# A change to a kernel

A Trainium2 kernel in raw Bass. Each change is traced through the code before it is run; then its result is given, and at the end why.

## The inputs

From the reference program:

~~~python
D_MODEL = 2048
BATCH = 1
SEQ = 256
DEPTH = 1
GRID_W = 64
CTX_LEN = 256
N_MIXERS = 3
N_MOD = 6
EPS = 1e-6
NEG_INF = -1e30
D_FF = 5632
FFN_CONV = 3
CHUNK = 128
A_WIDTH = 2 * D_MODEL
A_GROUPS = 16
NA_HEADS = 16
NA_HEAD_DIM = D_MODEL // NA_HEADS
NA_KH_MAX = 8
NA_KW = 16
RNN_WIDTH = D_MODEL
RNN_HEADS = 16
RNN_HEAD_DIM = RNN_WIDTH // RNN_HEADS
RNN_CONV = 4
RG_C = 8.0
N_A_LAYERS = (DEPTH + N_MIXERS - 1) // N_MIXERS
N_B_LAYERS = (DEPTH + N_MIXERS - 2) // N_MIXERS
N_C_LAYERS = (DEPTH + N_MIXERS - 3) // N_MIXERS
DEPTH_2 = 2
CHUNK_2 = 64
N_META = 16
ROPE_THETA = 500000.0
NORM_EPS = 1e-5
N_A_LAYERS_2 = DEPTH_2 // 2
N_B_LAYERS_2 = DEPTH_2 - N_A_LAYERS_2
A_HEADS = 8
A_HEAD_DIM = D_MODEL // (2 * A_HEADS)
A_ROT = A_HEAD_DIM // 4
A_QBLOCK = 128
B_HEAD_DIM = 64
B_Q_HEADS = D_MODEL // B_HEAD_DIM
B_KV_HEADS = 4
B_GROUP = B_Q_HEADS // B_KV_HEADS
B_ROT = B_HEAD_DIM // 4
WINDOW = 128
WINDOW_CHUNKS = WINDOW // CHUNK_2
_drawn_inputs = setup_inputs
def setup_inputs(seed=0):
    out = dict(first_inputs(seed))
    for name, value in second_inputs(seed + 1).items():
        if name != "x":
            out[name + "_2"] = value
    return out
def setup_inputs(seed=0):
    import zlib
    import numpy as np
    out = dict(_drawn_inputs(seed))
    spreads = {}
    factors = {'ffn_conv_b': 3.44,
     'a_norm_2': 3.418,
     'a_lambda_q2_2': 3.05,
     'a_subln_2': 6.989,
     'kv_norm_2': 8.0,
     'b_norm_2': 8.0,
     'b_sinks_2': 8.0,
     'final_norm_2': 2.751}
    for name, (base, spread) in spreads.items():
        noise = np.random.default_rng([zlib.crc32(name.encode()), seed]).standard_normal(out[name].shape)
        drawn = base * np.exp(spread * noise) if base else spread * noise
        out[name] = jnp.asarray(drawn.astype(out[name].dtype))
    for name, factor in factors.items():
        out[name] = (out[name] * factor).astype(out[name].dtype)
    return out
~~~

## The kernel

This version passes the check below. Parts that the changes do not touch are left out, as marked.

~~~python
from contextlib import ExitStack
import concourse.bass as bass
from concourse import mybir
F32 = mybir.dt.float32
F32R = mybir.dt.float32r
ALU = mybir.AluOpType
ACT = mybir.ActivationFunctionType
AX = mybir.AxisListType
P = 128
D = 2048
T = 256
NM = 16
L = T + NM
KT = D // P
EPS1, EPS2 = 1e-6, 1e-5
# ... lines 16 to 20 left out
BH = 64
NEG = -1e30
BLK = ((0, 128), (128, 16), (144, 128))
XB = (0, 2)
ITEM_KEYS = ((0, 144), (P, 16), (0, L))
ITEM_BLOCKS = ((0, 1), (1,), (0, 1, 2))
G_IN = 0
# ... lines 28 to 46 left out
PE_MOD = ((6,), (3,), (3,), (3,))
# ... lines 48 to 61 left out
def mod_columns(g, last=True):
# ... lines 63 to 68 left out
def due(t, step, items=True, before=True):
    out = []
    for i, a in enumerate(ITEM_AT):
        if items and a + step == t:
            out.append((i, 1))
        if before and a + step == t + 24:
# ... lines 75 to 78 left out
O_RAW, O_HI, O_LO = BASE, BASE + 32 * KB, BASE + 48 * KB
O_XT = BASE + 64 * KB
O_V = BASE + 98 * KB
O_W = BASE + 130 * KB
O_ACC = BASE + 164 * KB
O_H = BASE + 180 * KB
O_ADA = BASE + 196 * KB
# ... lines 86 to 96 stand in the diff
Z_SPLIT = 768
PART_AT = {"n2": 0, "f": 8, "b": 24, "z": 36}
DG_AT = {"n1": 1, "n2": 2, "a": 3, "b": 4}
A_TURN_AT = [6 * n + 8 + i for n in range(4) for i in range(4)]
F_PART_AT = {10: (0, 0, 64), 16: (1, 1, 64), 17: (0, 2, 80), 22: (2, 3, 64), 23: (1, 4, 80), 28: (3, 5, 64),
# ... lines 102 to 120 left out
    def __init__(self, eng, sem, base=0):
        self.eng, self.sem, self.base, self.n = eng, sem, base, 0
# ... lines 123 to 128 left out
def program(nc, a, out):
    with ExitStack() as ctx:
        sems = {}
        def sem(name):
            if name not in sems:
                sems[name] = ctx.enter_context(nc.semaphore(name))
            return sems[name]
# ... lines 136 to 146 left out
        whi = place("whi", [P, 4, 2, 512], O_HI, F32R)
        wlo = place("wlo", [P, 4, 2, 512], O_LO, F32R)
        xt_ = place("xt_", [P, 2, KT * L], O_XT, F32R)
        xth, xtl = (xt_[:, i, 0:KT * T].rearrange("p (k q) -> p k q", q=T) for i in range(2))
# ... lines 151 to 162 left out
        acc = place("acc", [P, 2, D], O_ACC)
# ... lines 164 to 235 left out
        ident = place("ident", [P, P], O_S)
# ... lines 237 to 241 left out
        st = place("st", [P, 160], O_S + 1920)
        neghalf = place("neghalf", [P, 8], O_S + 2560)
# ... lines 244 to 256 left out
        ps = ctx.enter_context(nc.psum_tensor("ps", [P, 8, 512], F32))
# ... lines 258 to 274 left out
        def _(sp):
            def slab(G, q, w, k, col):
                if not isinstance(G, int) or G > 0:
                    sp.wait_ge(lo_ready, units_before(G) - 8 + 2 * q + 2)
                dst = raw[:, q].rearrange("p u k n -> p (u k) n")
                sp.dma_start(dst, tiles(w)[k][:, :, bass.ds(col, 512)]).then_inc(ld[q], 16)
            def chunk(G, w, k0, col):
# ... lines 282 to 303 left out
            for n in range(20):
                slab(G_IN + 3 + n // 4, n % 4, w_in, n % 4, n // 4 * 512 + (3 * 512 + GW))
                if n % 5 < 4:
# ... lines 307 to 311 left out
                    sp.dma_start(ada2[:, k % 4], ada_w[k * P:k * P + P, 2 * D:3 * D]).then_inc(mod_loaded[k % 4], 16)
# ... lines 313 to 346 left out
        def _(pool):
            pool.memset(ident[:, :], 0.0).then_inc(sem("pool_own"), 1)
            pool.memset(ones[:, :], 1.0).then_inc(sem("const_ready"), 1)
            pool.memset(neghalf[:, :], -0.5).then_inc(sem("pool_own"), 1)
# ... lines 351 to 354 left out
            def acc_start(j, dst, n):
# ... lines 356 to 359 left out
                pool.dma_start(dst[0:1, :], ada_b[:, j * D:(j + 1) * D]).then_inc(sem("acc_started"), 16)
            def stream_ada(j, k0, start=0, end=KT):
                for first, loop in (((0, False), (1, True)) if k0 == 0 and start == 0 else ((start, True),)):
                    def two(k):
                        for half in range(2):
                            if loop:
                                pool.wait_ge(ada_step, 2 * k + 2 * k0 - 1 + half)
                            src = ada_w[bass.ds(k * P, P), j * D + half * 1024:j * D + half * 1024 + 1024]
                            pool.dma_start(ada[:, half], src).then_inc(al[half], 16)
                    if loop:
                        with pool.Fori(first, end) as k:
                            two(k)
                    else:
                        two(first)
            def rsqrt(name, cin, cout, w, scale, eps, parts=P):
                x, y = st[0:parts, cin:cin + w], st[0:parts, cout:cout + w]
                pool.tensor_scalar(x, x, scale, eps, ALU.mult, ALU.add).then_inc(sem("rs1"), 1)
                pool.wait_ge(sem("rs1"), RS1_AT[name])
                pool.tensor_tensor(y, x, neghalf[0:parts, 0:w], ALU.pow).then_inc(sem("rs"), 1)
            pool.wait_ge(sem("ss_n1"), 2)
            rsqrt("n1", 0, 4, 2, 1.0 / D, EPS1)
            pool.wait_ge(mod_turned, mod_columns(3))
            acc_start(2, acc[:, 0], 0)
            acc_start(3, acc[:, 1], 1)
            stream_ada(3, 0, 0, 2)
            pool.wait_ge(sem("ssv_ready"), 1)
            rsqrt("v", 8, 12, 2, 1.0 / GW, EPS1)
            stream_ada(3, 0, 2)
            pool.wait_ge(unit_used, units_before(G_OUT))
            acc_start(4, acc4[:, :], 2)
            stream_ada(4, 16, 0, 3)
# ... lines 391 to 400 stand in the diff
            pool.wait_ge(sem("meta_squared"), 1)
            pool.wait_ge(sem("rs"), RS_AT["f"])
            own = Own(pool, sem("pool_own"), 2)
            rf = st[:, 28:30]
            own(pool.tensor_tensor(st[:, 44:46], rf, rf, ALU.mult))
            own(pool.tensor_tensor(st[:, 32:34], st[:, 32:34], st[:, 44:46], ALU.mult))
            own(pool.tensor_scalar(st[:, 32:35], st[:, 32:35], 1.0 / D, EPS2, ALU.mult, ALU.add))
            own(pool.tensor_tensor(st[:, 36:39], st[:, 32:35], neghalf[:, 0:3], ALU.pow))
            own(pool.tensor_tensor(st[:, 36:38], st[:, 36:38], rf, ALU.mult))
            pool.tensor_scalar(st[:, 40:43], st[:, 36:39], -AH ** -0.5, None, ALU.mult).then_inc(sem("rs"), 1)
            for i in range(ITEMS):
                pool.wait_ge(sem("oss"), i + 1)
                x, y = st[:, 100:101], st[:, 101:102]
                pool.tensor_scalar(x, x, 1.0 / 256, EPS2, ALU.mult, ALU.add).then_inc(sem("ors1"), 1)
                pool.wait_ge(sem("ors1"), i + 1)
                pool.tensor_tensor(y, x, neghalf[:, 0:1], ALU.pow).then_inc(sem("ors"), 1)
# ... lines 417 to 429 left out
                               vb[0:NM, 1, :].rearrange("p (j d) -> p j d", d=BH)).then_inc(sem("kd_ready"), 16)
            for n in range(16):
                pool.wait_ge(sem("b_exp"), 4 * n + 4)
                if n:
# ... lines 434 to 442 stand in the diff
                act.dma_start(dst, src).then_inc(sem(name), 16)
            def cast(G, r, first=False):
                if r % 2 == 0:
                    act.wait_ge(ld[r // 2], G * 16 + 16)
                if not first:
                    act.wait_ge(unit_used, units_before(G) + (r - 3))
                act.activation(whi[:, r % 4], raw[:, r // 2, r % 2], ACT.Copy).then_inc(hi_ready, 1)
            def sums(name, srcs, cin):
                for b, src in enumerate(srcs):
# ... lines 452 to 494 left out
            def v_out(c, par, used=None):
                act.wait_ge(unit_used, c * 8 + 8 if used is None else used)
# ... lines 497 to 513 left out
            for g in range(4):
# ... lines 515 to 517 left out
                for i in range(6):
# ... lines 519 to 521 left out
                    for k in (4 * g + 2 * i, 4 * g + 2 * i + 1) if i < 2 else ():
                        if k > 3:
                            act.wait_ge(sem("nl"), k - 3)
                        elif k % 2 == 0:
                            act.wait_ge(sem("start_copied"), k // 2 + 2)
                        if i:
                            act.activation(n1full[:, k % 4, :], n1t[:, k, :], ACT.Identity, bias=mcol[:, 0, k:k + 1],
                                           scale=acol[:, k:k + 1])
                        act.activation(xth[:, k, :], n1t[:, k, :], ACT.Identity, bias=mcol[:, 0, k:k + 1],
                                       scale=acol[:, k:k + 1]).then_inc(sem("nh"), 1)
# ... lines 532 to 549 left out
            def u_chunk(c, par, first=False, last=False):
                for r in range(8):
# ... lines 552 to 563 left out
                    if r == 6:
                        act.wait_ge(sem("small_turned"), c + 1)
                        act.wait_ge(sem("rs"), RS_AT["v"])
                        for tok in range(2):
                            act.activation(wsc[:, tok].rearrange("p g q -> p (g q)"), ps[:, 6, 0:256], ACT.Copy,
                                           scale=st[:, 12 + tok:13 + tok]).then_inc(sem("turned_copied"), 1)
# ... lines 570 to 619 left out
            def taps(y, x, blk, fsem):
                for n in range(4):
                    act.activation(y[:, n], x[:, n], ACT.Identity, bias=cw[:, 3, bass.ds(blk + n, 1)],
                                   scale=cw[:, 1, bass.ds(blk + n, 1)]).then_inc(sem(fsem), 1)
# ... lines 624 to 727 left out
            def group_act(j, t, before=True):
# ... lines 729 to 737 left out
                if t == 5:
                    act.wait_ge(sem("v_turned"), j)
                    for b in (2, 0, 1):
                        w, r = BLK[b][1], A_SCALE[b]
                        for pair, x in enumerate((vx0, vx1[j % 2])):
                            cp = act.activation(x[0:w, b, :], ps[0:w, 4 + b, pair * 256:pair * 256 + 256], ACT.Copy,
                                                scale=st[0:w, r:r + 1])
# ... lines 745 to 763 left out
            act.wait_ge(sem("rs"), RS_AT["a"])
# ... lines 765 to 767 left out
            def gate_out(g):
                for c in range(4):
                    act.wait_ge(sem("bank_read"), (12 + g) * 4 + (c + 1))
                    act.activation(gth[:, c, :], g2[:, c, :], ACT.Tanh, scale=0.5).then_inc(sem("gth_ready"), 1)
# ... lines 772 to 823 left out
            def pair_out(n, func, dst, done):
                for tok in range(2):
                    if tok == 0:
                        act.wait_ge(sem("pair_done"), n + 1)
# ... lines 828 to 832 left out
            def gate_out(j):
                for b in range(2):
                    act.wait_ge(sem("pair_read"), 2 * j + 8 + b + 1)
                    act.activation(gb1[:, b, :], gb2[:, b, :], ACT.Tanh, scale=0.5).then_inc(sem("gb_ready"), 1)
            for t in range(72):
                for k in B_AGAIN_AT.get(t, ()):
                    act.wait_ge(sem("nt"), TILES0["again"] + k // 2 * 2 + 2)
                    act.activation(token_cols(xmh_, k * L),
                                   ps[:, 6 + k // 2 % 2, k % 2 * T:k % 2 * T + T].rearrange("p (b q) -> p b q", q=P),
                                   ACT.Copy, scale=cols[:, 80 + k:81 + k]).then_inc(sem("nh"), 1)
                if t == 0:
                    act.wait_ge(sem("rs"), RS_AT["b"])
# ... lines 845 to 849 left out
                if t == 7:
                    act.wait_ge(sem("vb_turned"), 1)
                    for b, (c0, w) in enumerate(BLK):
                        bank, col = ((1, 0), (1, 256), (0, 0))[b]
# ... lines 854 to 872 left out
                if t % 8 == 6 and t > 40:
                    j = t // 8 - 5
                    act.wait_ge(sem("gb_prod"), j + 1)
                    act.activation(obh[:, 4 * j:4 * j + 4, :], gb2[:, :, :].rearrange("p b (c q) -> p (b c) q", q=T),
                                   ACT.Copy, scale=0.5).then_inc(sem("obh_ready"), 1)
                cast(*at(G_B, t))
            load(bcastz[:, :], a["final_norm_2"].rearrange("(o n) -> o n", o=1).broadcast_to([P, D]), "bcast_loaded")
# ... lines 880 to 885 left out
            def stored(b):
                act.wait_ge(sem("rs"), RS_AT[f"z{b}"])
                act.wait_ge(sem("premultiplied"), 3)
                act.activation(h[:, b, 0:Z_SPLIT], hz[:, b, 0:Z_SPLIT], ACT.Copy,
                               scale=st[:, 60 + b:61 + b]).then_inc(sem("result_ready"), 1)
# ... lines 891 to 897 stand in the diff
                dve.wait_ge(hi_ready, units_before(G) + (r + 1))
                dve.tensor_tensor(wlo[:, r % 4], raw[:, r // 2, r % 2], whi[:, r % 4].bitcast(F32),
                                  ALU.subtract).then_inc(lo_ready, 1)
            def ada_add(k, kt, half, dst):
                dve.wait_ge(al[half], k * 16 + 16)
                if not isinstance(k, int) or k:
                    dve.wait_ge(ada_step, k * 2 + (half - 1))
                y = dst[:, half * 1024:half * 1024 + 1024]
                dve.scalar_tensor_tensor(out=y, in0=ada[:, half], scalar=ccol[:, bass.ds(kt, 1)], in1=y,
                                         op0=ALU.mult, op1=ALU.add).then_inc(ada_step, 1)
            def total(name, outs, col=64, end=None):
                nb = outs.shape[1]
                dve.wait_ge(sem("part"), PART_AT[name] + 4 * nb if end is None else end)
                dve.tensor_reduce(outs, st[:, col:col + 4 * nb].rearrange("p (n b) -> p b n", b=nb), AX.X,
                                  ALU.add).then_inc(sem("ss_" + ("a" if col == 80 else name)), 1)
            def diagonals(name, cols_widths):
                dve.wait_ge(sem("rs"), RS_AT[name])
# ... lines 915 to 921 left out
            def n2_low(k):
                dve.wait_ge(sem("nh"), TILES0["n2"] + k + 1)
                dve.scalar_tensor_tensor(out=xtl[:, k, :], in0=nrm[:, k, :], scalar=mcol[:, 2, k:k + 1],
                                         in1=xth[:, k, :].bitcast(F32), op0=ALU.add, op1=ALU.subtract)\
                   .then_inc(sem("nl"), 1)
# ... lines 927 to 934 left out
            own = Own(dve, sem("dve_own"))
            def mod_group(g, between):
                n = 0
                for d in range(8):
# ... lines 939 to 941 left out
                    for i in range(2):
# ... lines 943 to 946 left out
                        else:
                            dve.wait_ge(mod_added, mod_adds(g, d) - 2 + i)
                            dve.scalar_tensor_tensor(out=y, in0=mod_slots[mod_slot(g, d)][:, i], scalar=ccol[:, k:k + 1], in1=y,
                                                     op0=ALU.mult, op1=ALU.add).then_inc(mod_added, 1)
# ... lines 951 to 961 left out
            def mod_between(g):
                def between(d):
                    if g == 0 and d == 1:
                        dve.wait_ge(sem("rs"), RS_AT["n1"])
# ... lines 966 to 974 left out
            for g in range(4):
                mod_group(g, mod_between(g))
                if g == 0:
                    dve.wait_ge(sem("start_turned"), 2)
                    own(dve.tensor_copy(bcol[:, :, :].rearrange("p j k -> p (j k)"), ps[:, 0, 130:162]))
                    own(dve.tensor_copy(fcol[:, :], ps[:, 0, 114:130]))
                    own(dve.tensor_copy(cols[:, :], ps[:, 0, 0:114]))
                    dve.tensor_tensor(again[:, :], fcol[:, :], cols[:, C_AN], ALU.mult).then_inc(sem("cols_ready"), 1)
                for u in (6 * g, 6 * g + 1):
                    lo(G_IN + u // 8, u % 8)
                mod_gain(g)
                for i in range(4 if g < 3 else 6):
                    u = 6 * g + i
# ... lines 988 to 997 stand in the diff
                    if i > 1:
                        lo(G_IN + u // 8, u % 8)
            def add2(k):
                dve.wait_ge(mod_loaded[k % 4], ada2_landed(k))
                if k:
                    dve.wait_ge(mod_added, mod_adds(3, 7) + k)
                dve.scalar_tensor_tensor(out=acc[:, 0], in0=ada2[:, k % 4], scalar=ccol[:, k:k + 1], in1=acc[:, 0],
                                         op0=ALU.mult, op1=ALU.add).then_inc(mod_added, 1)
            dve.wait_ge(sem("acc_started"), 16)
            for p in range(40):
                lo(G_IN + 3 + p // 8, p % 8)
# ... lines 1009 to 1034 left out
            def u_chunk(c, first=False):
                for r in range(8):
                    if first and r == 4:
                        dve.wait_ge(sem("ssv"), 16)
                        dve.tensor_reduce(st[:, 8:10], st[:, 64:80].rearrange("p (c t) -> p t c", t=2), AX.X,
                                          ALU.add).then_inc(sem("ssv_ready"), 1)
# ... lines 1041 to 1051 left out
            def residual(n, par, gate, s, base, toks=(0, 1)):
                gy = gy1 if s == "resid" else gy2
                for tok in toks:
# ... lines 1055 to 1061 left out
                    dve.tensor_tensor(hc, hc, y, ALU.add).then_inc(sem(s), 1)
            for n in range(4):
                for t in range(16):
# ... lines 1065 to 1068 left out
                    if n == 0 and t == 12:
                        dve.wait_ge(sem("mred"), 1)
                        dve.tensor_reduce(mcol[:, 2], ps[:, 4:8, :].rearrange("p b (k q) -> p (b k) q", q=P), AX.X,
                                          ALU.add).then_inc(sem("mcol3"), 1)
# ... lines 1073 to 1076 left out
                    if n == 3 and t == 15:
                        dve.wait_ge(sem("mred"), 2)
                        own(dve.tensor_reduce(mcol[:, 3], ps[:, 4:8, :].rearrange("p b (k q) -> p (b k) q", q=P), AX.X,
                                              ALU.add))
                        dve.scalar_tensor_tensor(out=acol[:, :], in0=mcol[:, 3], scalar=1.0, in1=cols[:, C_G1],
                                                 op0=ALU.add, op1=ALU.mult).then_inc(sem("n2_scaled"), 1)
                    if n and t == 3:
# ... lines 1084 to 1086 left out
                            dve.wait_ge(sem("modb_ready"), 4)
                        residual(n - 1, (n - 1) % 2, acc[:, 0], "resid", 0)
                    lo(*at(G_OUT, 16 * n + t))
                    if n == 0 and t == 9:
                        dve.wait_ge(sem("acc_started"), 48)
# ... lines 1092 to 1098 stand in the diff
                        ada_add(32 + i // 2, i // 2, i % 2, acc[:, 1])
            for t in range(3):
                lo(G_FFN[0][0], t)
            sq = st[:, 16:18]
            dve.wait_ge(sem("part"), PART_AT["n2"] + 6)
            own(dve.tensor_reduce(sq, st[:, 64:70].rearrange("p (n b) -> p b n", b=2), AX.X, ALU.add))
            own(dve.tensor_scalar(sq, sq, 1.0 / D, EPS1, ALU.mult, ALU.add))
            dve.wait_ge(unit_used, units_before(G_OUT + 8))
            residual(3, 1, acc[:, 0], "resid", 0)
            dve.wait_ge(sem("part"), PART_AT["n2"] + 8)
            dve.scalar_tensor_tensor(out=sq, in0=st[:, 70:72], scalar=1.0 / D, in1=sq, op0=ALU.mult,
                                     op1=ALU.add).then_inc(sem("ss_n2"), 1)
            lo(G_FFN[0][0], 3)
            dve.wait_ge(sem("rs"), RS_AT["n2"])
# ... lines 1113 to 1116 left out
            def summed(x, bank, lsem, F, done):
                dve.wait_ge(sem(lsem), F + 1)
                dve.tensor_tensor(x[:, :, :], x[:, :, :], ps[:, bank:bank + 4, 0:T], ALU.add).then_inc(sem(done), 1)
            def side_taps(y, x, blk, ysem, F, done):
                dve.wait_ge(sem(ysem), F * 4 + 4)
                for n in range(4):
                    dve.scalar_tensor_tensor(out=y[:, n, 1:T], in0=x[:, n, 0:T - 1],
                                             scalar=cw[:, 0, bass.ds(blk + n, 1)], in1=y[:, n, 1:T],
                                             op0=ALU.mult, op1=ALU.add).then_inc(sem("tap_" + ysem), 1)
# ... lines 1126 to 1146 left out
            def a_in(t):
                if t in GAINED_AT:
                    gained(*GAINED_AT[t])
                if t - 4 in A_TURN_AT:
                    k = A_TURN_AT.index(t - 4)
                    dve.wait_ge(sem("nh"), TILES0["a"] + k + 1)
                    dve.scalar_tensor_tensor(out=token_cols(xml_, k * L), in0=token_cols(ps[:, 4 + k % 3, :], 0),
                                             scalar=again[:, k:k + 1], in1=token_cols(xmh_, k * L).bitcast(F32),
                                             op0=ALU.mult, op1=ALU.subtract).then_inc(sem("nl"), 1)
# ... lines 1156 to 1164 left out
            for p, ((f0, nf), (gu, gd)) in enumerate(zip(FPARTS, G_FFN)):
                def pair(f, first=False):
                    F = f + f0
                    for t in range(16):
                        if first and p and t == 3:
                            dve.wait_ge(unit_used, units_before(gu))
                            residual(3, 1, acc[:, 0], "resid_f", 8 * (p - 1))
# ... lines 1172 to 1178 left out
                            summed(gs, 0, "gs_low", F, "gs_ready")
                        if t == 12:
                            side_taps(yg, gs, F * 4, "yg_ready", F, "yg_done")
                        if first and p == 0:
                            n2_tiles(t)
# ... lines 1184 to 1194 stand in the diff
                for t in range(8 * nf):
                    n, r = t // (2 * nf), t % (2 * nf)
                    if p == 0 and t < 2:
                        ada_add(47, 15, t, acc[:, 1])
# ... lines 1199 to 1214 left out
            def a_setup(t):
# ... lines 1216 to 1231 left out
                if t == 11:
# ... lines 1233 to 1236 left out
                    dve.tensor_scalar(st[0:1, 119:120], st[0:1, 118:119], -0.2, None, ALU.add).then_inc(sem("lam_sum"), 1)
# ... lines 1238 to 1246 left out
            def scaled_out(n, G, dst):
                for c in range(4):
                    if c < 3:
                        dve.wait_ge(bank_done, n * 3 + (c + 1))
                    else:
                        dve.wait_ge(unit_used, units_before(G))
                    dve.tensor_tensor(dst[:, c, :], ps[:, c, 0:L], rb_a[:, :], ALU.mult).then_inc(sem("bank_read"), 1)
            def rope(j, q):
# ... lines 1255 to 1266 left out
                dve.tensor_tensor(x, rt3[:, :, :], rt2[:, :, :], ALU.add).then_inc(sem("rope_done"), 1)
            def item_dve(t, j, items=True, before=True):
                for i, back in due(t, 4, items, before):
# ... lines 1270 to 1273 left out
                    for e in range(2):
                        dve.tensor_tensor_reduce(out=sc[:, e, 0:nk], in0=ps[:, 4 + e, 0:nk], in1=maskA[:, b // 2, 0:nk],
                                                 scale=st[:, r:r + 1], scalar=-NEG, op0=ALU.add, op1=ALU.min,
                                                 accum_out=st[:, 104 + e:105 + e]).then_inc(sem("a_max"), 1)
                for i, back in due(t, 4, items, before):
# ... lines 1279 to 1286 left out
                    dve.scalar_tensor_tensor(out=wd[:, 0:nk], in0=ex[:, 1, 0:nk], scalar=st[:, 110:111],
                                             in1=wd[:, 0:nk], op0=ALU.mult, op1=ALU.add).then_inc(sem("a_w"), 1)
# ... lines 1289 to 1320 left out
            def gate_silu(g):
                for c in range(4):
                    dve.wait_ge(sem("gth_ready"), g * 4 + c + 1)
                    dve.scalar_tensor_tensor(out=g2[:, c, :], in0=gth[:, c, :], scalar=1.0, in1=g2[:, c, :],
                                             op0=ALU.add, op1=ALU.mult).then_inc(sem("g_silu"), 1)
# ... lines 1326 to 1357 left out
            for t in range(8, 40):
                if t in Y_ADD_AT:
                    y_add(Y_ADD_AT.index(t))
                for k in B_IN_AT.get(t, ()):
                    dve.wait_ge(sem("nh"), TILES0["b"] + k + 1)
                    dve.scalar_tensor_tensor(out=xml[:, k, :], in0=ps[:, 4 + k % 4, 0:L], scalar=cols[:, 64 + k:65 + k],
                                             in1=xmh[:, k, :].bitcast(F32), op0=ALU.mult, op1=ALU.subtract)\
                       .then_inc(sem("nl"), 1)
# ... lines 1366 to 1376 left out
            def rope_k():
# ... lines 1378 to 1382 left out
                dve.tensor_tensor(kk[:, 0:2, :], kt1[:, :, :], kt2[:, :, :], ALU.add).then_inc(sem("kk_ready"), 1)
# ... lines 1384 to 1386 left out
            def quad_scores(t):
                for n in scored(t):
# ... lines 1389 to 1393 left out
                    for i in range(4):
                        dve.tensor_tensor_reduce(out=sb_[:, i, 0:nk], in0=ps[:, 4 + i, 0:nk], in1=maskB[:, tok, 0:nk],
                                                 scale=-BH ** -0.5, scalar=nsink[:, h0 + i:h0 + i + 1], op0=ALU.add,
# ... lines 1397 to 1427 left out
            def gb(j):
                if j:
                    dve.wait_ge(sem("obh_ready"), j)
                for b in range(2):
                    if b == 0:
                        dve.wait_ge(sem("pair_done"), j + 5)
                    else:
                        dve.wait_ge(unit_used, units_before(G_B + j + 5))
                    dve.tensor_tensor(gb2[:, b, :].rearrange("p (c q) -> p c q", q=T),
                                      ps[:, b, :].rearrange("p (c q) -> p c q", q=T),
                                      rb_b[:, :, :].rearrange("p (o b) q -> p o (b q)", o=1).broadcast_to([P, 2, T]),
                                      ALU.mult).then_inc(sem("pair_read"), 1)
            def gb_silu(j):
                for b in range(2):
                    dve.wait_ge(sem("gb_ready"), j * 2 + b + 1)
                    dve.scalar_tensor_tensor(out=gb2[:, b, :], in0=gb1[:, b, :], scalar=1.0, in1=gb2[:, b, :],
                                             op0=ALU.add, op1=ALU.mult).then_inc(sem("gb_silu"), 1)
# ... lines 1445 to 1455 left out
            for t in range(72):
                for k in B_AGAIN_AT.get(t, ()):
                    dve.wait_ge(sem("nh"), TILES0["again"] + k // 2 * 2 + 2)
                    dve.scalar_tensor_tensor(
# ... lines 1460 to 1462 left out
                        op0=ALU.mult, op1=ALU.subtract).then_inc(sem("nl"), 1)
# ... lines 1464 to 1473 left out
                if n >= 0 and n < 4 and t % 8 in (4, 5):
                    tok = t % 8 - 4
                    dve.wait_ge(sem("pair_read"), n * 2 + tok + 1)
# ... lines 1477 to 1499 left out
            for b in range(2):
                if b == 0:
                    dve.wait_ge(sem("pair_done"), 10)
                else:
                    dve.wait_ge(unit_used, units_before(G_BOUT + 4))
                residual(3, 1, None, "resid_b", 0, (b,))
                dve.wait_ge(sem("resid_b"), 7 + b)
                dve.tensor_tensor(hz[:, b, 1536:D], h[:, b, 1536:D], bcastz[:, 1536:D], ALU.mult)\
# ... lines 1508 to 1533 stand in the diff
                    for r in rs:
                        if tok == 0:
                            pe.wait_ge(lo_ready, units_before(G) + (r + 1))
                        for i in range(2):
                            xs = [x[:, k0 + 2 * r + i, tok * P:tok * P + P] for x in (xh, xl)]
                            for n, (x, w) in enumerate(((0, whi), (0, wlo), (1, whi))):
                                mm = pe.matmul(ps[:, bank + tok, :], xs[x], w[:, r % 4, i, :],
                                               start=False, stop=r == last and i == 1 and n == 2)
                        if tok:
                            mm.then_inc(unit_used, 1)
                    if tok == 0:
                        mm.then_inc(sem("pair_done"), 1)
            def chan_unit(G, r, xh, xl, n_tok, bank, first, last, chunk=None, counted=False, resid=None):
                pe.wait_ge(lo_ready, units_before(G) + (r + 1))
                for c in range(4):
                    if first and chunk is not None:
                        pe.wait_ge(sem("bank_read"), chunk * 4 + (c - 3))
# ... lines 1551 to 1560 left out
            def up_unit(G, r, bank, first, last, resid=None):
                pe.wait_ge(lo_ready, units_before(G) + (r + 1))
                for c in range(4):
                    if first and resid is not None and c > 1:
                        pe.wait_ge(sem("resid_f"), resid + (c - 3))
                    both = ps[:, bank + c, :].rearrange("p (b q) -> p b q", q=T)
                    for i in range(2):
                        k = 2 * r + i
                        pe.matmul(both, whi[:, r % 4, i, c * P:c * P + P], xt_[:, :, k * T:k * T + T],
                                  start=first and i == 0, stop=last and i == 1, skip_group_check=True)
# ... lines 1571 to 1576 stand in the diff
                for jb in range(8):
                    for i in range(2):
                        k = 2 * d + i
                        mm = pe.matmul(ps[:, bank, 8 * s + jb:8 * s + jb + 1],
                                       mod_slots[mod_slot(g, d)][:, i, jb // 4, jb % 4 * P:jb % 4 * P + P], ccol[:, k:k + 1],
                                       start=i == 0, stop=i == 1)
                mm.then_inc(mod_turned, 1)
            def mod_last(g):
                bank, s = 6 + g % 2, len(PE_MOD[g])
# ... lines 1586 to 1601 left out
            pe.transpose(ps[:, 2, 0:16], crows[:, :], ident[0:16, 0:16]).then_inc(sem("start_turned"), 1)
# ... lines 1603 to 1609 left out
                                   h[:, tok, k * P:k * P + P], dg1[:, tok, :], start=True, stop=True)
                mm.then_inc(sem("nt"), 1)
            pe.wait_ge(sem("start_copied"), 1)
            pe.wait_ge(sem("rows_loaded"), 16 * 10)
            pe.transpose(ps[:, 0, 0:96], rows[0:96, 0, :], ident[0:96, 0:96])
# ... lines 1615 to 1629 stand in the diff
                pe.wait_ge(sem("v_ready"), c * 2 - 2)
                for r in range(8):
                    tok_unit(G_IN + c, r, xth, xtl, 2 * r, 2 * par, r == 0, r == 7)
            v_chunk(3, 1)
            with pe.Fori(2, 4) as i:
# ... lines 1635 to 1680 left out
            for n in range(4):
# ... lines 1682 to 1687 left out
                for t in range(16):
# ... lines 1689 to 1705 left out
                    if n == 3 and t in N2_TURN_AT:
                        i = N2_TURN_AT.index(t)
# ... lines 1708 to 1711 left out
                        for k in range(4):
                            b = k % 2
                            mm = pe.transpose(ps[:, i % 2, k * P:k * P + P],
                                              h[:, b, (2 * i + k // 2) * P:(2 * i + k // 2) * P + P], ident[:, :])
                        mm.then_inc(sem("nt"), 2)
                    if n == 0 and t % 2 == 0:
                        pe.wait_ge(sem("usl_ready"), t + 2)
# ... lines 1719 to 1733 stand in the diff
                    pe.wait_ge(sem("resid_f"), 18 + k // 4 * 2)
                    if k >= 3:
                        pe.wait_ge(sem("nl"), TILES0["a"] + k - 2)
                    for src, c0 in ((h[:, 0], 0), (h[:, 1], P + NM)):
                        mm = pe.transpose(ps[:, 4 + k % 3, c0:c0 + P], src[:, k * P:k * P + P], ident[:, :])
                    mm.then_inc(sem("nt"), 1)
                if t == 10:
                    pe.wait_ge(sem("meta_loaded"), 16)
                    for k in range(KT):
                        mm = pe.transpose(ps[:, 7, k * NM:k * NM + NM], hm[0:NM, k * P:k * P + P], ident[0:NM, 0:NM])
                    mm.then_inc(sem("meta_turned"), 1)
            for p, ((f0, nf), (gu, gd)) in enumerate(zip(FPARTS, G_FFN)):
                def pair(f, first=False):
# ... lines 1747 to 1752 left out
                    for r in range(8):
                        if first and p == 0:
                            pe.wait_ge(sem("nl"), TILES0["n2"] + 2 * r + 2)
# ... lines 1756 to 1783 left out
            def item_pe(t, j, items=True, before=True):
                for i, back in due(t, 3, items, before):
# ... lines 1786 to 1789 left out
                    for kb in ITEM_BLOCKS[b]:
                        kc, w = BLK[kb]
                        k0 = ITEM_KEYS[b][0]
# ... lines 1793 to 1828 left out
            def heads(j, items=True, before=True):
                for t in range(24):
# ... lines 1831 to 1833 left out
                    if not items and t < 8:
                        pe.wait_ge(sem("nl"), TILES0["a"] + 2 * t + 2)
# ... lines 1836 to 1842 left out
                    chunk = None if isinstance(j, int) and j * 3 + t // 8 == 0 else j * 3 + t // 8
# ... lines 1844 to 1870 left out
            def turn_again(t):
                if 0 <= t + 3 < 8:
                    r = t + 3
                    pe.wait_ge(sem("nl"), TILES0["again"])
                    if r > 1:
                        pe.wait_ge(sem("nl"), TILES0["again"] + 2 * r - 2)
# ... lines 1877 to 1884 left out
                    pe.wait_ge(sem("nl"), TILES0["b"] + 4 * j)
# ... lines 1886 to 1889 left out
                    pe.wait_ge(sem("nl"), TILES0["b"] + 4 * j)
# ... lines 1891 to 1897 left out
                    pe.wait_ge(sem("nl"), TILES0["b"] + 2 * (t - 32) + 2)
# ... lines 1899 to 1906 left out
            def kv_turn():
# ... lines 1908 to 1913 left out
                for b, (c0, w) in enumerate(BLK):
                    bank, col = ((1, 0), (1, 256), (0, 0))[b]
# ... lines 1916 to 1957 left out
            def gate_unit(t):
                chunk, r = t // 8, t % 8
# ... lines 1960 to 1962 left out
                        pe.wait_ge(sem("pair_read"), chunk * 2 + c // 2 - 1)
# ... lines 1964 to 1970 left out
                        mm.then_inc(sem("pair_done"), 1)
# ... lines 1972 to 1980 left out
                    pe.wait_ge(sem("nl"), TILES0["again"] + 2 * t + 2)
# ... lines 1982 to 2055 left out
~~~

## The check

Each version is built for the chip and then run in the instruction-level simulator with its race detector on. The run must end, and the outputs must be finite and agree with the reference within bounds. A version can fail by a data race, a semaphore race, a deadlock, NaN or inf, wrong values, a read of memory that it has not written, or a refusal by the build. The simulator fills memory that was never written with NaN and refuses most reads of bytes that still belong to an earlier tile.

## Change 1, to the kernel above

~~~diff
--- before.py
+++ after.py
@@ -86,11 +86,11 @@
 O_S = BASE + 204 * KB
 def at(G, t):
     return G + t // 8, t % 8
-ADA4_AT = [(0, t) for t in (9, 11, 13, 15)] + [(n, t) for n in (1, 2) for t in range(16) if t % 4 < 3]\
-    + [(3, t) for t in (0, 1, 2, 4)]
-ADA5_OUT_AT = (5, 6, 8, 9, 10, 12, 13, 14)
+ADA4_AT = [(0, t) for t in (9, 11, 13, 15)] + [(n, t) for n in (1, 2) for t in (0, 4, 5, 6, 8, 9, 10, 12, 13, 14)]\
+    + [(3, t) for t in (0, 1, 2, 4, 5, 6, 7, 8)]
+ADA5_OUT_AT = (12, 13)
 ADA5_FIRST_AT = (10, 12, 14, 15)
-ADA5_AT = (0, 2, 6, 8, 10, 14)
+ADA5_AT = (0, 1, 2, 6, 8, 9, 10, 14)
 TILES0 = {"n1": 0, "n2": 16, "a": 32, "b": 48, "again": 64}
 RS1_AT = {"n1": 1, "v": 2, "f": 3, "b": 4}
 RS_AT = {"n1": 1, "v": 2, "n2": 3, "f": 4, "a": 5, "b": 6, "z0": 7, "z1": 8}
@@ -391,10 +391,10 @@
             pool.wait_ge(sem("mred"), 1)
             acc_start(5, acc[:, 1], 3)
             stream_ada(4, 16, 3)
-            stream_ada(5, 32, 0, 5)
+            stream_ada(5, 32, 0, 2)
             pool.wait_ge(sem("ss_n2"), 1)
             pool.tensor_tensor(st[:, 20:22], st[:, 16:18], neghalf[:, 0:2], ALU.pow).then_inc(sem("rs"), 1)
-            stream_ada(5, 32, 5)
+            stream_ada(5, 32, 2)
             pool.wait_ge(sem("ss_f"), 1)
             rsqrt("f", 24, 28, 2, 1.0 / D, EPS1)
             pool.wait_ge(sem("ss_a"), 1)
@@ -434,9 +434,8 @@
                     pool.wait_ge(sem("b_wturned"), n)
                 pool.tensor_copy(ebm[:, :].rearrange("p (i m) -> p i m", m=32)[:, :, 0:NM],
                                  eb_[:, :, P:P + NM]).then_inc(sem("b_meta"), 1)
-            for b in range(2):
-                pool.wait_ge(sem("ss_z"), b + 1)
-                pool.tensor_tensor(st[:, 60 + b:61 + b], st[:, 56 + b:57 + b], neghalf[:, 0:1], ALU.pow).then_inc(sem("rs"), 1)
+            pool.wait_ge(sem("ss_z"), 1)
+            pool.tensor_tensor(st[:, 60:61], st[:, 56:57], neghalf[:, 0:1], ALU.pow).then_inc(sem("rs"), 1)
         @block.scalar
         def _(act):
             def load(dst, src, name):
@@ -891,7 +890,12 @@
             for b in range(2):
                 act.wait_ge(sem("resid_b"), 7 + b)
                 part("z", 3, [h[:, 0], h[:, 1]], 3, toks=(b,))
+                if b:
+                    act.wait_ge(sem("ss_z"), 2)
+                    act.activation(st[:, 61:62], st[:, 59:60], ACT.Sqrt).then_inc(sem("rs"), 1)
                 stored(b)
+                if b == 0:
+                    act.activation(st[:, 58:59], neghalf[:, 0:1], ACT.Sqrt, scale=-1.0)
         @block.vector
         def _(dve):
             def lo(G, r):
@@ -988,10 +992,10 @@
                     if i == 0:
                         dve.wait_ge(sem("gain_n1"), g + 1)
                         dve.wait_ge(sem("start_copied"), 2 * g + 2)
-                        for k in (4 * g, 4 * g + 1):
+                    for k in (4 * g + 2 * i, 4 * g + 2 * i + 1) if i < 2 else ():
+                        if i == 0:
                             own(dve.tensor_scalar(n1full[:, k % 4, :], n1t[:, k, :], acol[:, k:k + 1], mcol[:, 0, k:k + 1],
                                                   ALU.mult, ALU.add))
-                    for k in (4 * g + 2 * i, 4 * g + 2 * i + 1) if i < 2 else ():
                         dve.wait_ge(sem("nh"), k + 1)
                         dve.tensor_tensor(xtl[:, k, :], n1full[:, k % 4, :], xth[:, k, :].bitcast(F32), ALU.subtract)\
                            .then_inc(sem("nl"), 1)
@@ -1092,7 +1096,7 @@
                     if (n, t) in ADA4_AT:
                         i = ADA4_AT.index((n, t))
                         ada_add(16 + i // 2, i // 2, i % 2, acc4[:, :])
-                    if n == 3 and t == 5:
+                    if n == 3 and t == 10:
                         dve.wait_ge(sem("acc_started"), 64)
                     if n == 3 and t in ADA5_OUT_AT:
                         i = ADA5_OUT_AT.index(t)
@@ -1184,11 +1188,11 @@
                         if not (first and p == 0 and t < 4):
                             lo(*at(gu + f * 2, t))
                         if p == 0 and first and t in ADA5_FIRST_AT:
-                            i = ADA5_FIRST_AT.index(t) + 8
+                            i = ADA5_FIRST_AT.index(t) + 2
                             ada_add(32 + i // 2, i // 2, i % 2, acc[:, 1])
                         if p == 0 and not first and t in ADA5_AT:
                             i = ADA5_AT.index(t)
-                            ada_add(f * 3 + (35 + i // 2), f * 3 + (3 + i // 2), i % 2, acc[:, 1])
+                            ada_add(f * 4 + (31 + i // 2), f * 4 + (i // 2 - 1), i % 2, acc[:, 1])
                 pair(0, True)
                 with dve.Fori(1, nf) as f:
                     pair(f)
@@ -1508,26 +1512,38 @@
                    .then_inc(sem("premultiplied"), 1)
                 dve.wait_ge(sem("part"), PART_AT["z"] + 7 + b)
                 own(dve.tensor_reduce(st[:, 56 + b:57 + b], st[:, 64 + b:72:2], AX.X, ALU.add))
-                dve.tensor_scalar(st[:, 56 + b:57 + b], st[:, 56 + b:57 + b], 1.0 / D, EPS2, ALU.mult, ALU.add)\
-                   .then_inc(sem("ss_z"), 1)
+                if b:
+                    own(dve.tensor_scalar(st[:, 57:58], st[:, 57:58], 1.0 / D, EPS2, ALU.mult, ALU.add))
+                    dve.reciprocal(st[:, 59:60], st[:, 57:58]).then_inc(sem("ss_z"), 1)
+                else:
+                    dve.tensor_scalar(st[:, 56:57], st[:, 56:57], 1.0 / D, EPS2, ALU.mult, ALU.add).then_inc(sem("ss_z"), 1)
                 dve.wait_ge(sem("premultiplied"), 4 + b)
                 dve.wait_ge(sem("rs"), RS_AT[f"z{b}"])
                 dve.tensor_scalar(h[:, b, Z_SPLIT:D], hz[:, b, Z_SPLIT:D], st[:, 60 + b:61 + b], None, ALU.mult)\
                    .then_inc(sem("result_ready"), 1)
         @block.tensor
         def _(pe):
-            def tok_unit(G, r, xh, xl, k0, bank, first, last, chunk=None, step=P):
+            def tok_unit(G, r, xh, xl, k0, bank, first, last, chunk=None, step=P, tile=None):
                 pe.wait_ge(lo_ready, units_before(G) + (r + 1))
-                for tok in range(2):
-                    if first and chunk and chunk > 1:
-                        pe.wait_ge(sem("pair_read"), chunk * 2 + tok - 1)
+                def product(tok, i):
+                    xs = [x[:, k0 + i, tok * step:tok * step + P] for x in (xh, xl)]
+                    for n, (x, w) in enumerate(((0, whi), (0, wlo), (1, whi))):
+                        mm = pe.matmul(ps[:, bank + tok, :], xs[x], w[:, r % 4, i, :],
+                                       start=first and i == 0 and n == 0, stop=last and i == 1 and n == 2)
+                    return mm
+                if tile is not None:
                     for i in range(2):
-                        xs = [x[:, k0 + i, tok * step:tok * step + P] for x in (xh, xl)]
-                        for n, (x, w) in enumerate(((0, whi), (0, wlo), (1, whi))):
-                            mm = pe.matmul(ps[:, bank + tok, :], xs[x], w[:, r % 4, i, :],
-                                           start=first and i == 0 and n == 0, stop=last and i == 1 and n == 2)
-                    if last and tok == 0 and chunk is not None:
-                        mm.then_inc(sem("pair_done"), 1)
+                        pe.wait_ge(sem("nl"), tile + i + 1)
+                        for tok in range(2):
+                            mm = product(tok, i)
+                else:
+                    for tok in range(2):
+                        if first and chunk and chunk > 1:
+                            pe.wait_ge(sem("pair_read"), chunk * 2 + tok - 1)
+                        for i in range(2):
+                            mm = product(tok, i)
+                        if last and tok == 0 and chunk is not None:
+                            mm.then_inc(sem("pair_done"), 1)
                 mm.then_inc(unit_used, 1)
             def halves(G, rs, xh, xl, k0, bank, last):
                 for tok in range(2):
@@ -1571,6 +1587,9 @@
                         mm = pe.matmul(ps[:, bank + c, 0:T], wlo[:, r % 4, i, c * P:c * P + P], xth[:, k, :],
                                        start=False, stop=last and i == 1, skip_group_check=True)
                 mm.then_inc(unit_used, 1)
+            def keep_warm(bank, n):
+                for _ in range(n):
+                    pe.transpose(ps[:, bank, 384:512], ident[:, :], ident[:, :])
             def mod_column(g, d):
                 bank, s = 6 + g % 2, PE_MOD[g].index(d)
                 pe.wait_ge(mod_loaded[mod_slot(g, d)], mod_landed(g, d))
@@ -1615,15 +1634,17 @@
             pe.transpose(ps[:, 0, 96:162], rows[0:66, 1, :], ident[0:66, 0:66]).then_inc(sem("start_turned"), 1)
             mod_column(0, 6)
             for g in range(4):
+                if g == 3:
+                    keep_warm(7, 22)
                 mod_last(g)
+                if g == 3:
+                    keep_warm(7, 18)
                 if g == 0:
                     pe.wait_ge(sem("start_copied"), 9)
                     pe.wait_ge(sem("cols_ready"), 1)
                 for u in range(6 * g, 6 * g + 6):
                     c, k = first_unit(u)
-                    if u < 6 * g + 2:
-                        pe.wait_ge(sem("nl"), k + 2)
-                    tok_unit(G_IN + u // 8, u % 8, xth, xtl, k, 2 * c, k == 0, k == 14)
+                    tok_unit(G_IN + u // 8, u % 8, xth, xtl, k, 2 * c, k == 0, k == 14, tile=k if u < 6 * g + 2 else None)
                     if u == 6 * g + 3 and g < 3:
                         mod_column(g + 1, 3)
             def v_chunk(c, par):
@@ -1719,15 +1740,18 @@
                     tok_unit(*at(G_OUT, 16 * n + t), ush, usl, 2 * t, 2 * (n % 2), t == 0, t == 15)
             pe.wait_ge(sem("n2_scaled"), 1)
             for b in range(2):
+                keep_warm(0, (8, 3)[b])
                 pe.wait_ge(sem("resid"), 7 + b)
                 for k in range(4):
                     mm = pe.transpose(ps[:, 4 + k // 2, k % 2 * T + b * P:k % 2 * T + b * P + P],
                                       h[:, b, (12 + k) * P:(12 + k) * P + P], ident[:, :])
             mm.then_inc(sem("nt"), 4)
+            keep_warm(0, 14)
             pe.wait_ge(sem("dg"), DG_AT["n2"])
             for b in range(2):
                 mm = pe.transpose(ps[:, 6, b * P:b * P + P], dg[:, b, :], ident[:, :])
             mm.then_inc(sem("small_turned"), 1)
+            keep_warm(0, 20)
             def turned_a(t):
                 if t in A_TURN_AT:
                     k = A_TURN_AT.index(t)
~~~

### Trace

1. The hunks, in order.
   - Schedule tables: `ADA4_AT`, `ADA5_OUT_AT`, `ADA5_AT` (`ada`, `acc4`, `acc[:, 1]`, `ada_step`, `al`).
   - Pool: `stream_ada(5, 32, ...)` is cut at 2 instead of 5.
   - Pool end: only z0 is computed there.
   - Scalar end: a Sqrt makes `st[:, 61:62]` and raises `rs`; a spare Sqrt writes `st[:, 58:59]`.
   - Vector first product: the order of `n1full` and `xtl` work.
   - Vector: the `acc_started` 64 wait moves from t 5 to 10; ADA5 indices change.
   - Vector end: a reciprocal into `st[:, 59:60]`.
   - PE: `tok_unit` gains `tile`.
   - PE: `keep_warm` writes `ps[:, bank, 384:512]`, bank 7 twice at g=3 and bank 0 after the output product.

2. ADA4 count. Old: 4 + 2·12 + 4 = 32. New: 4 + 2·10 + 8 = 32. Times ascend, so `i` runs 0..31 in order and k runs 16..31. Pool's `stream_ada(4, 16, 0, 3)` waits at most for `2*2 + 32 - 1 + 1` = 36, reached by the four entries at n=0 (32+4). This closes.

3. ADA5 count. OUT gives i 0,1: k=32. FIRST gives i=2..5: k=33,34, kt=1,2. The loop at f=1 gives `f * 4 + 31` = 35..38 with kt 3..6; f=2 gives 39..42; f=3 gives 43..46 with kt 11..14. The old formula `f*3+35` needed f=1..3 to reach 46, so nf=4 there. The tail adds k=47. Every half is added once.

4. Does Pool block before `ss_n2`? `stream_ada(5, 32, 0, 2)` loads k=32,33. Its last wait is 2·1+64-1+1 = 66, and the OUT adds at t=12,13 bring `ada_step` to 66. Vector then reaches `ss_n2` without another `ada` load. The rest starts at k=34 with waits 67 and 68, met by the FIRST adds of k=33. No cycle. `acc_started` 64 at t=10 precedes the first add to `acc[:, 1]` at t=12.

5. ADA4 now ends at n=3, t=8 rather than t=4. Vector's unit 8 needs cast 8, which waits for `unit_used` through unit 4. As far as `unit_used` goes, a PE wait for the finished row at t=5 or later is therefore safe. Vector needs `mred` 2 only at t=15. The PE lines that make it are left out.

6. z1. Vector: `own(dve.tensor_scalar(...57...))`, then `reciprocal` to column 59 with `ss_z` 2. Scalar waits for 2, takes Sqrt into 61, raises `rs` to 8. sqrt(1/(ms+eps)) is the intended value. Could Pool's 7 and Scalar's 8 be swapped? `stored(0)` on Scalar waits for `rs` 7 first, so 8 follows 7. `stored(1)` and Vector wait for 8 before reading 61. Deadlock? Scalar issues `part` for tok 1 before waiting for `ss_z` 2; Vector needs that part, its own `premultiplied`, and `rs` 7 from Pool. All are met.

7. Spare Sqrt: input -0.5 times -1.0 is 0.5, finite. `neghalf` was set by Pool long before; Pool's `pow` ops and `rs` 7 order it before Scalar. Nothing printed reads column 58, and 59 is written by Vector before its reader.

8. `n1full`: for g=1, i=0, k=4: `tensor_scalar` to slot 0, `own` wait, `nh` 5, subtract, then k=5. Scalar's `nh` for k=4 waits for `nl` 1 only and writes no `n1full` at i=0. Slots differ between neighbours. This closes.

9. `tok_unit` with `tile`: for k=0, the waits are `nl` 1 then 2; each covers `xtl[:, k0+i]`, and Vector waited for the matching `nh`. Start flags fire once per bank (`i == 0 and n == 0`, tok 0 and 1 in separate banks). `mm` is tok 1, i=1, the last product, so `unit_used` is still raised last. `tile=0` is handled by `is not None`.

10. `keep_warm(7, 22)` at g=3, before `mod_last(3)`. `mod_column(3, 3)` used bank `6 + 3 % 2` = 7, columns 0..7, in closed start/stop groups. The transposes clear only written-bits, not data, and write 384..511. Group 1, the last earlier user of bank 7, was read before Vector could reach g=2. Operands are `ident`, already used by PE. Harmless to data.

11. `keep_warm(7, 18)` after `mod_last(3)`. `mod_last` takes `bank, s = 6 + g % 2, len(PE_MOD[g])`: bank 7 again, beside the columns of `mod_column`. Its results have to leave PSUM for `mod_gain(3)` to form the columns `acol` and `mcol` that the tiles k=12..15 need. What orders that read against the 18 transposes? PE issues them directly after `mod_last(3)`, with no printed wait. The next printed PE waits are `lo_ready` and `nl` inside `tok_unit`, after the transposes. Formerly PE went from `mod_last` to those waits and then wrote banks 0 to 5, and the next group's column went to the other of banks 6 and 7.

12. Bytes are disjoint: low columns against 384..511. The Trainium skill's PSUM page says this does not help: a PE write and a VectorE or ScalarE access to one bank in one quadrant collide whatever the columns, and must be guarded by bank. The transposes cover all 128 partitions, and the gain columns are per-partition values over 128 partitions. The reader starts when `mod_last` signals, the moment at which the 18 writes begin. The bodies of `mod_last` and `mod_gain` are left out, so a wait at the end of `mod_last` is not excluded; but these transposes are placed to fill exactly the span in which the gains are read and applied.

13. `keep_warm(0, 8)` after the output product. At n=3 the product is in banks 2 and 3, and `N2_TURN_AT` puts tiles in `ps[:, i % 2]`. Tiles 0..11 make i=0..5, so i=4 is last in bank 0, with k=3 in columns 384..511. Is its copy done? `n2_scaled` comes from Vector at t=15; the copying lines are left out. Copies made before cast 15 would be ordered through `hi_ready` and `lo_ready`. Not settled. The residual of n=3 reads banks 2 and 3, the later transposes use 4 to 6, and FFN starts bank 0 afresh in PE order, so the other bank-0 calls add nothing.

14. Weighing. The schedules, counts, `rs` order, `tile` path and z1 arithmetic close. The fault met first is step 11: PE writes to bank 7 that no printed line orders against the read of `mod_last(3)`'s columns in the same bank. Step 13 is a weaker possibility of the same kind. The forecast is a PSUM bank conflict, tempered by the left-out bodies.

Verdict before the run: it fails with a data race (chance of passing: 42 in 100).

### Result

The version failed with a data race.

~~~text
PsumBankConflict: PSUM bank conflict (core 0): DVE READ(ps) and the earlier PE WRITE(ps) both use PSUM bank 7, partitions 0-31, and nothing orders them: the earlier instruction is PE instruction #387 and engine DVE is only synchronized with PE instructions through #369.
Prior Instruction I-9719 :  PE Matmult out=[dt.float32@ps_set+3968:[[4096, 128], [1, 128]]] in=[dt.float32@ident_145_set:[[128, 128], [1, 128]], dt.float32@ident_145_set:[[128, 128], [1, 128]]] start_tensor_calc=True stop_tensor_calc=True is_transpose=True tile_size=(128, 128) tile_position=(0, 0) 
Current Instruction I-5408 : DVE TensorReduce wait:S[start_turned]>=10 out=[dt.float32@msum_165_set:[[8, 128], [1, 8]]] in=[dt.float32@ps_set+3584:[[4096, 128], [1, 8], [8, 2]]] op=AluOpType.add axis=AxisListType.X  update:S[dve_own]++1
~~~

## Trying a fix

Step 11 holds: PE instruction 387 minus 369 is 18, the transposes of `keep_warm(7, 18)`, and the DVE `TensorReduce` waits only for `start_turned` 10 before reading bank 7. They need a bank with no pending reader; bank 6's group-2 reader is ordered.

~~~diff
--- before.py
+++ after.py
@@ -1639,5 +1639,5 @@
                 mod_last(g)
                 if g == 3:
-                    keep_warm(7, 18)
+                    keep_warm(6, 18)
                 if g == 0:
                     pe.wait_ge(sem("start_copied"), 9)
~~~

Group 2 put its columns in bank 6, and PE's `nl` waits for tiles 8 to 11 come after DVE formed the gains from them. Bank 7 is then left alone during group 3's reduce. No count changes. The remaining risk is a left-out reader of bank 6, or the bank 0 calls of step 13, whose `N2_TURN_AT` copies stand in left-out lines and which the first fault may have hidden. Chance of passing: 85 in 100.

The patched version passed the check.

The run confirms that moving the 18 transposes to bank 6 removes the conflict; the patched version was not run on a chip. This cures the fault: no wait is added, and the filler transposes stay. Nothing of the change is given up. That DVE had read group 2's columns before PE's `nl` waits passed rests on left-out lines. The pass shows no second fault at the bank 0 calls.

## Why change 1 failed

The rule is to order accesses by bank and quadrant, not by address; it comes from the message and the PSUM page. Before the change, PE went on from `mod_last(3)` to the `nl` waits for group 3's tiles and to banks 0 to 5.

A chip would be harmed where the two overlap in time: that page measures TensorE writes against VectorE reads at disjoint columns raising `PSUM_COLLISION`, with wrong data read. Not run on a chip.

The trace in hindsight. The cause was reached. Steps 11 and 12 decided it, and both hold. They leaned on the left-out bodies of `mod_last` and `mod_gain`; the result settles that no wait in them orders the read against the transposes. Step 10's finding on the first call agrees with the message, which names a later write, and the patched version keeps that call in bank 7 and passes. Step 13's doubt about `keep_warm(0, 8)` is settled for the checker: the patched version keeps that call too. The same pass covers the schedule, `rs` and `tile` changes of steps 2 to 9, in the simulator only.

To carry over. When filler matmuls or transposes are added after a PE signal, find which PSUM bank the signalled reader uses. Either put the filler where no unordered access touches the same bank and quadrant, or make PE wait for that read first; separate columns of one bank give no protection.
